# A change to a kernel

A Trainium2 kernel in raw Bass. Each change is traced through the code before it is run; then its result is given, and at the end why.

## The inputs

From the reference program:

~~~python
D_MODEL = 1024
BATCH = 1
SEQ = 128
DEPTH = 2
DEC_BATCH = 1
DEC_SEQ = 512
PAST_LEN = 128
GRID_W = 64
N_EVEN = (DEPTH + 1) // 2
N_ODD = DEPTH // 2
NORM_EPS = 1e-6
GDN_HEADS = 4
GDN_DK = 128
GDN_DV = 128
GDN_CONV_W = 5
GDN_CHUNK = 64
HY_CH = 512
HY_ORDER = 2
HY_CONV_W = 3
HY_EMB = 33
HY_BANDS = (HY_EMB - 1) // 2
HY_FILTER_HIDDEN = 64
HY_DECAY_TARGET = 1e-2
HY_SHORT_DECAY_PCT = 0.3
HY_LONG_DECAY_PCT = 1.5
GQA_HEADS = 4
GQA_KV_HEADS = 2
GQA_HEAD_DIM = 128
MLA_HEADS = 4
MLA_Q_RANK = 256
MLA_KV_RANK = 128
MLA_NOPE_DIM = 128
MLA_ROPE_DIM = 64
MLA_V_DIM = 128
ROPE_THETA = 10000.0
Q_BLOCK = 128
GDN_QK_W = GDN_HEADS * GDN_DK
GDN_W = GDN_HEADS * GDN_DV
EVEN_SPLITS = (GDN_QK_W, GDN_QK_W, GDN_W, 2 * GDN_HEADS, 2 * GDN_HEADS, GDN_W, HY_CH, HY_CH, HY_CH, HY_CH)
EVEN_IN = sum(EVEN_SPLITS)
EVEN_MIX = GDN_W + HY_CH
GQA_W = GQA_HEADS * GQA_HEAD_DIM
GQA_KV_W = GQA_KV_HEADS * GQA_HEAD_DIM
MLA_W = MLA_HEADS * MLA_V_DIM
ODD_IN = sum(ODD_SPLITS)
~~~

The reference program's inputs, by name, type and shape:

~~~text
x_prompt: float32 [1, 128, 1024]
x_sample: float32 [1, 512, 1024]
state_gdn_fwd: float32 [1, 1, 4, 128, 128]
state_gdn_bwd: float32 [1, 1, 4, 128, 128]
cache_gqa_k: float32 [1, 1, 128, 2, 128]
cache_gqa_v: float32 [1, 1, 128, 2, 128]
cache_mla_ckv: float32 [1, 1, 128, 128]
cache_mla_kpe: float32 [1, 1, 128, 64]
c: float32 [1, 1024]
c_ctx: float32 [1024]
mod_w: float32 [2, 1024, 3072]
mod_b: float32 [2, 3072]
pre_norm_g: float32 [2, 1024]
post_norm_g: float32 [2, 1024]
even_in_w: float32 [1, 1024, 4112]
gdn_conv_w: float32 [1, 5, 1536]
gdn_a_log: float32 [1, 2, 4]
gdn_dt_bias: float32 [1, 2, 4]
gdn_norm_g: float32 [1, 128]
hyena_conv_w: float32 [1, 3, 1536]
hyena_conv_b: float32 [1, 1536]
hyena_ffn_w1: float32 [1, 33, 64]
hyena_ffn_b1: float32 [1, 64]
hyena_ffn_w2: float32 [1, 64, 64]
hyena_ffn_b2: float32 [1, 64]
hyena_ffn_w3: float32 [1, 64, 2048]
hyena_sin_freq: float32 [1, 2, 64]
hyena_bias: float32 [1, 2, 512]
even_out_w: float32 [1, 1024, 1024]
odd_in_w: float32 [1, 1024, 2496]
gqa_q_norm_g: float32 [1, 128]
gqa_k_norm_g: float32 [1, 128]
mla_q_norm_g: float32 [1, 256]
mla_q_up: float32 [1, 256, 768]
mla_kv_norm_g: float32 [1, 128]
mla_kv_up: float32 [1, 128, 1024]
odd_out_w: float32 [1, 1024, 1024]
~~~

## The kernel

This version passes the check below. Parts that the changes do not touch are left out, as marked.

~~~python
import math
from contextlib import ExitStack
import numpy as np
import concourse.bass as bass
from concourse import mybir
F32 = mybir.dt.float32
I32 = mybir.dt.int32
ALU = mybir.AluOpType
ACT = mybir.ActivationFunctionType
AXX = mybir.AxisListType.X
P = 128
D = 1024
KD = D // P
LS, LP = 512, 128
NT = (LS + LP) // P
TS = LS // P
TP = TS
TOK = LS + LP
H = 4
CH = 512
EPS = 1e-6
BANKS = 8
Q0, K0, V0, AB0, ZG0, HV0, HX10, HX20, HG0 = 0, 512, 1024, 1536, 1552, 2064, 2576, 3088, 3600
GQ0, GK0, GG0, MQ0, MG0 = 0, 512, 1024, 1536, 1984
RQ, RKV, ROPE = 256, 128, 64
WC = 256
WSLOTS = 3
ZPAD = TOK + 8
CMW = TOK + 4
CMP = LS + 4
BASE = 16
LEVELS = [16, 32, 64]
GROUPS = [[0, 1], [2, 3, 4]]
CHAINS = [2 * len(g) for g in GROUPS]
EARLY = [(0, j) for j in range(8)]
LATE = [(1, j) for j in range(8)] + [(0, j) for j in range(8, 12)]
LAST = [(1, j) for j in range(8, 12)]
def row(which):
    return ("row%d.%d" % which, 1)
def col(which):
    return ("col%d.%d" % which, 1)
def with_two(name, n):
    return [(name, 3), row(LATE[n]), col(LATE[n]), row(LATE[n + 1]), col(LATE[n + 1])]
SPEC_PAIRS = [("spec%d" % n, 2) for n in range(12)]
FILLS = [("film", 2), ("vectors", 2), ("film2", 2), ("filt0", 2 * NT), row((0, 0)), ("filt1", 2 * NT),
         col((0, 0)), row((0, 1)), row((0, 2))] \
    + SPEC_PAIRS[0:2] + [col((0, 1)), col((0, 2)), row((0, 3))] + SPEC_PAIRS[2:4] + [col((0, 3)), row((0, 4))] \
    + SPEC_PAIRS[4:6] + [col((0, 4)), row((0, 5))] + SPEC_PAIRS[6:8] + [col((0, 5)), row((0, 6))] \
    + SPEC_PAIRS[8:10] + [col((0, 6)), row((0, 7))] + SPEC_PAIRS[10:12] + [col((0, 7))] \
    + [("hT0", 2 * NT)] + with_two("hv0", 0) + with_two("hv1", 2) + with_two("hx10", 4) + [("tr_hv", NT)] \
    + with_two("hx11", 6) + with_two("hx20", 8) \
    + [("tr_hx", NT), ("fft0", 10), ("hx21", 3), ("hg0", 3), ("fft0_back", 5), ("ab", 1), ("fft1", 10), ("hg1", 3),
       ("in_q0", 3), ("fft1_back", 5)] + with_two("in_q1", 10) + [
         ("in_k0", 3), ("cumsum", 1), ("tr_q", NT), ("in_k1", 3), ("in_v0", 3), ("tr_k", NT),
         ("sums01", 4), ("in_v1", 3), ("back", 2 * NT), ("keys01", 4), ("sums23", 4), ("in_z1", 3), ("sums4", 2),
         ("tr_v", NT),
         ("inv0", CHAINS[0]), ("inv0_0", 3 * CHAINS[0]), ("keys2", 2), ("inv0_1", 3 * CHAINS[0]), ("keys3", 2),
         ("inv0_2", 3 * CHAINS[0]), ("keys4", 2), ("in_z0", 3),
         ("inv1", CHAINS[1]), ("inv1_0", 3 * CHAINS[1]), ("inv1_1", 3 * CHAINS[1]), ("inv1_2", 3 * CHAINS[1]),
         ("scan", 10 * NT),
         ("gate0", 4), ("tr_o", NT), ("out0", 4 * NT),
         row(LAST[0]), row(LAST[1]), ("hT1.0", 2), row(LAST[2]), ("hT1.1", 2), row(LAST[3]), ("hT1.2", 6),
         col(LAST[0]), col(LAST[1]), col(LAST[2]), col(LAST[3]), ("in_tm", 6 * NT), ("in_g", 12), ("tr_att", 3 * NT + 1),
         ("q_nope", 5), ("q_pe", NT), ("k_nope", 6), ("v_up", NT + 1), ("tr_qpe", NT),
         ("att", 8 * 11 + 2 * 3 + 4), ("out1", 4 * NT)]
UNITS = [("sample", 0), ("sample", 1), ("sample", 2), ("sample", 3), ("prompt", 0),
         ("sample", 4), ("sample", 5), ("sample", 6), ("sample", 7), ("prompt", 4)]
def fill_starts(fills):
    start, at = {}, 0
    for name, n in fills:
        start[name] = at
        at += n
    return start
GATE_UNITS = (4, 6)
def unit_fills(at):
    table = [None] * len(UNITS)
    order = [("s", 0), ("s", 1)]
    for u in range(len(UNITS)):
        order += [("t", u)] + ([("s", u + 2)] if u + 2 < len(UNITS) else []) + [("p", u)]
    for kind, u in order:
        n = {"s": 5, "t": 5, "p": 1}[kind] if UNITS[u][0] == "sample" else 1
        table[u] = dict(table[u] or {}, **{kind: at})
        at += n
        if kind == "p" and u in GATE_UNITS:
            table[u]["g"] = at
            at += 2
    return table
def inverse_fills(start):
    sums = {0: start["sums01"], 1: start["sums01"] + 2, 2: start["sums23"], 3: start["sums23"] + 2,
            4: start["sums4"]}
    keys = {0: start["keys01"], 1: start["keys01"] + 2, 2: start["keys2"], 3: start["keys3"], 4: start["keys4"]}
    groups = []
    for n, tiles in enumerate(GROUPS):
        groups.append({"tiles": tiles, "chains": [(t, d) for t in tiles for d in range(2)], "T1": start[f"inv{n}"],
                       "levels": [start[f"inv{n}_{l}"] for l in range(len(LEVELS))]})
    return groups, sums, keys
SCAN = [TP, 0, 1, 2, 3]
NORM_ORDER = [TP, 1, 2, 0, 3]
def constants():
    f32 = np.float32
    out = {}
    out["k_ident"] = np.eye(P, dtype=f32)
    e, c = np.arange(P)[:, None], np.arange(P)[None, :]
    out["k_masks"] = np.concatenate([e <= c, e < c, e >= c, e > c], axis=1).astype(f32)
    lvl = [(e // BASE == c // BASE).astype(f32), (e % BASE == c[:, 0:BASE]).astype(f32),
           (e // BASE % 2 == 0).astype(f32), (e // BASE % 2 == 1).astype(f32), np.zeros((P, 14), f32)]
    for d in range(2):
        for b in LEVELS:
            cols = np.arange(P).reshape(-1, 2, b)[:, d, :].reshape(1, -1)
            rows = np.arange(P)[:, None]
            lvl.append(((rows // (2 * b) == cols // (2 * b)) & ((rows // b) % 2 == 1 - d)).astype(f32))
    out["k_levels"] = np.concatenate(lvl, axis=1)
    n = LS
# ... lines 114 to 144 left out
    for width in (128, ROPE):
        r = width // 2
        half = r // 2
        inv = (10000.0 ** (-np.arange(half, dtype=f32) * 2.0 / r)).astype(f32)
        cs, sn = [], []
        for where in (pos // 64, pos % 64):
            a = (where.astype(f32)[:, None] * inv[None, :]).astype(f32)
            cs += [np.cos(a), np.cos(a)]
            sn += [-np.sin(a), np.sin(a)]
# ... lines 154 to 156 left out
def program(nc, a, out, consts):
    start = fill_starts(FILLS)
    ctx = ExitStack()
    with ctx:
        def sb(name, shape, dt=F32):
            return ctx.enter_context(nc.sbuf_tensor(name, shape, dt))
        def sem(name):
            return ctx.enter_context(nc.semaphore(name))
        ps = ctx.enter_context(nc.psum_tensor("ps", [P, BANKS, 512], F32))
        ctx.enter_context(nc.allow_non_contiguous_dma("small parameter vectors"))
        hT = sb("hT", [P, KD, TOK])
# ... lines 168 to 193 left out
        def view(at, *shape):
            n = int(np.prod(shape))
            v = phase[:, at:at + n]
            if len(shape) == 1:
                return v
            names = "abcd"[:len(shape)]
            return v.rearrange(f"p ({' '.join(names)}) -> p {' '.join(names)}",
                               **{k: s for k, s in zip(names, shape)})
# ... lines 202 to 227 left out
        YP = xreg[:, 0:NT * 512].rearrange("p (t n) -> p t n", t=NT)
        YQ = xreg[:, NT * 512:2 * NT * 512].rearrange("p (t n) -> p t n", t=NT)
# ... lines 230 to 232 left out
        Uinv = view(12800, 2 * NT, 512)
        intraT = view(17920, 2 * NT, 512)
        o_acc = view(23040, NT, 512)
        levels = view(25616, 160 + 2 * 64 * len(LEVELS))
# ... lines 237 to 243 left out
        def two(ap):
            return ap.rearrange("p (d n) -> p d n", d=2)
        Tinv = [two(view(n, 1024)) for n in (0, 1024)] + [two(hflat[:, n:n + 1024]) for n in (0, 1024, 2048)]
        Xl = [two(mflat[:, n:n + 512]) for n in (0, 512)] + [two(hflat[:, n:n + 512]) for n in (3072, 3584, 4096)]
        wall = wring[:, :, :, :].rearrange("p s k c -> p (s k c)")
        LT = [two(wall[:, n:n + 1024]) for n in (0, 1024, 2048, 3072)] + [two(xs[:, 4128:5152])]
        TH = [H * len(g) for g in GROUPS]
# ... lines 251 to 256 left out
        def spread(n, e):
            v = xs[:, 2048 + 192 * e:2240 + 192 * e] if e < 10 else view(27408 + 192 * (e - 10), 192)
            return v[:, 0:BASE * TH[n]].rearrange("p (h c) -> p h c", h=TH[n])
        gm0 = [two(xs[:, n:n + 1024]) for n in (2048, 3072)]
        rr, vn, S, Sp = dec[0], dec[1], gm0[0], gm0[1]
# ... lines 262 to 276 left out
        probT = [view(7936, NT, 512), view(10496, NT, 512)]
        GE, BE, CS, EG, NEG, TOT, KDF, GL, T0, T1, T3 = range(11)
        bank_full = [sem(f"bank_full{b}") for b in range(BANKS)]
        bank_free = [sem(f"bank_free{b}") for b in range(BANKS)]
# ... lines 281 to 319 left out
        Ysum_ready = sem("Ysum_ready")
        YQ_ready = sem("YQ_ready")
        hy_done = sem("hy_done")
        g_chain = sem("g_chain")
        g_act = sem("g_act")
        g_ready = sem("g_ready")
        o_zero = sem("o_zero")
        scal_ready = sem("scal_ready")
        sq2_ready = sem("sq2_ready")
        ss_ready = sem("ss_ready")
        rinv_ready = sem("rinv_ready")
        normed = sem("normed")
        expd = sem("expd")
        masked = sem("masked")
        U1_ready = sem("U1_ready")
        kd_ready = sem("kd_ready")
        S_ready = sem("S_ready")
        osq_ready = sem("osq_ready")
        oss_ready = sem("oss_ready")
        orstd_ready = sem("orstd_ready")
        on_ready = sem("on_ready")
        diag_ready = sem("diag_ready")
        ysq_ready = sem("ysq_ready")
        yrstd_ready = sem("yrstd_ready")
        x_ready = sem("x_ready")
        z_ready = sem("z_ready")
        osum_ready = sem("osum_ready")
        oinv_ready = sem("oinv_ready")
        onorm_ready = sem("onorm_ready")
        qpe_ready = sem("qpe_ready")
        cache_out = sem("cache_out")
# ... lines 351 to 360 left out
        turned_f = [start["hT0"] + n for n in range(2 * NT)], \
            [start["hT1.%d" % min(n // 2, 2)] + (n % 2 if n < 4 else n - 4) for n in range(2 * NT)]
        inv_groups, sum_f, key_f = inverse_fills(start)
        units = unit_fills(start["att"])
        last_tr = [g["levels"][-1] + 3 * len(g["chains"]) - 1 for g in inv_groups]
        def bank(f):
            return ps[:, f % BANKS, :]
        def wait_full(eng, f):
            eng.wait_ge(bank_full[f % BANKS], f // BANKS + 1)
        def wait_free(eng, f):
            if f >= BANKS:
                eng.wait_ge(bank_free[f % BANKS], f // BANKS)
        def wait_drained(eng, f):
            eng.wait_ge(bank_free[f % BANKS], f // BANKS + 1)
        def full(f):
            return bank_full[f % BANKS]
        def free(f):
            return bank_free[f % BANKS]
        def wchunk(i):
            return wring[:, slot_of[i], :, :]
        def wait_chunk(eng, i):
            eng.wait_ge(w_landed[slot_of[i]], 16 * (slot_of[:i].count(slot_of[i]) + 1))
        def toks(t):
            return slice(t * P, t * P + P)
        def cols(t):
            return slice(t * P, t * P + P) if t < TS else slice(CMP, CMP + P)
        def halves(ap, b):
            return ap.rearrange("p (h n two b) -> p h n two b", h=H, two=2, b=b)
        def chunk_list():
# ... lines 390 to 392 left out
            def modulation_chunk(which):
                return (mod[which[0]], WC * which[1], WC, row_f[which])
# ... lines 395 to 397 left out
            for n, f in enumerate(hy_rows):
                lst.append((even, columns[n], WC, f + 2))
                if n < 5:
                    lst += [late.pop(0), late.pop(0)]
            for half, f in enumerate(hy_gates):
                lst.append((even, HG0 + WC * half, WC, f + 2))
            for j, f in enumerate(qkv_f):
                lst.append((even, (Q0, K0, V0)[j // 2] + WC * (j % 2), WC, f + 2))
                if j == 1:
                    lst += late
            lst.append((even, ZG0 + WC, WC, start["in_z1"] + 2))
            lst.append((even, ZG0, WC, start["in_z0"] + 2))
            for j in range(4):
                lst.append((a["even_out_w"][0], WC * j, WC, start["out0"] + NT * j + NT - 1))
            lst += [modulation_chunk(which) for which in LAST]
            for n, c0 in enumerate((GQ0, GQ0 + WC, GK0, GK0 + WC, MQ0, MQ0 + WC)):
                lst.append((odd, c0, WC if n < 5 else RKV + ROPE, start["in_tm"] + NT * n + NT - 1))
            for j, c0 in enumerate((GG0, GG0 + WC, MG0, MG0 + WC)):
                lst.append((odd, c0, WC, start["in_g"] + 3 * j + 2))
            for j in range(4):
                lst.append((a["odd_out_w"][0], WC * j, WC, start["out1"] + NT * j + NT - 1))
            return lst
        chunks = chunk_list()
# ... lines 421 to 423 left out
        z1_at = chunk_of[start["in_z1"] + 2]
        slot_of = [i % WSLOTS for i in range(len(EARLY))]
        evens = 0
        for _, _, _, last in chunks[len(EARLY):z1_at - 4]:
# ... lines 428 to 445 left out
            def load_chunk(i):
                w, c0, n, last = chunks[i]
                if last == start["out0"] + NT - 1:
                    wait_full(sp, last_tr[-1])
                earlier = [n_ for n_ in range(i) if slot_of[n_] == slot_of[i]]
                if earlier:
                    wait_full(sp, chunks[earlier[-1]][3])
                sp.dma_start(wchunk(i)[:, :, 0:n], w[:, c0:c0 + n].rearrange("(k p) n -> p k n", p=P))\
                  .then_inc(w_landed[slot_of[i]], 16)
# ... lines 455 to 476 left out
        def _(pool):
            steps = [0]
            def chained(ins):
                steps[0] += 1
                ins.then_inc(pool_step, 1)
                pool.wait_ge(pool_step, steps[0])
# ... lines 483 to 508 left out
            def inverse_roots(dst, src, n, ready):
                chained(nc.gpsimd.tensor_scalar(src, src, 1.0 / n, EPS, ALU.mult, ALU.add))
                nc.gpsimd.tensor_tensor(dst, src, eps[:, 2:3].broadcast_to([P, src.shape[1]]), ALU.pow)\
                    .then_inc(ready, 1)
# ... lines 513 to 522 left out
            pool.wait_ge(hy_done, 5)
            pool.dma_start(levels, consts["k_levels"]).then_inc(gdn_in, 16)
            for n, src in enumerate((q_tm, k_tm)):
                for t in range(NT):
# ... lines 527 to 543 left out
            pool.wait_ge(g_act, 2)
            pool.wait_ge(U1_ready, 2 * NT)
            def root_heads(n):
                pool.wait_ge(oss_ready, n + 1)
                st = slice(4 * NORM_ORDER[n], 4 * NORM_ORDER[n] + 4)
                inverse_roots(stat[:, 1, st], stat[:, 0, st], P, orstd_ready)
# ... lines 550 to 621 left out
        def _(act):
            steps = [0]
            def chained(ins):
                steps[0] += 1
                ins.then_inc(act_step, 1)
                act.wait_ge(act_step, steps[0])
            def square_x(layer, t):
                if layer == 0:
                    act.wait_ge(x_in, 32)
                else:
                    act.wait_ge(x_ready, t + 1)
                if t >= 1 or layer == 1:
                    act.wait_ge(sq_ready, NT * layer + t)
                nc.scalar.activation(sqs_l[layer], x[:, t, :], ACT.Square, accum_out=stat[:, 0, t:t + 1])\
                    .then_inc(sq_ready, 1)
# ... lines 637 to 646 left out
            def take_sine(layer):
                act.wait_ge(arg_ready, layer + 1)
                nc.scalar.activation(h2, h2, ACT.Sin).then_inc(sin_ready, 1)
            def take_modulation_rows(which):
                for group in (EARLY, LATE):
                    if which in group[2:]:
                        wait_full(act, col_f[group[group.index(which) - 2]])
                f = row_f[which]
                wait_full(act, f)
                nc.scalar.activation(rows_at[which], bank(f)[:, 0:WC], ACT.Copy).then_inc(free(f), 1)
# ... lines 657 to 669 left out
            def take_even(f, dst):
                wait_full(act, f)
                nc.scalar.activation(dst, bank(f), ACT.Copy).then_inc(free(f), 1)
            def scale_x(t):
                act.wait_ge(rstd_ready, t + 1)
                nc.scalar.activation(x[:, t, :], x[:, t, :], ACT.Copy, scale=stat[:, 1, t:t + 1])\
                    .then_inc(xn_ready, 1)
            act.wait_ge(taps_ready, 4)
            for o in range(2):
# ... lines 679 to 713 left out
                else:
                    scale_x(4)
            def modulate_x(layer, tiles):
                for t in tiles:
                    f = turned_f[layer][2 * t]
                    wait_full(act, f)
                    if t == 0:
                        act.wait_ge(acol_ready, layer + 1)
                    for k in range(4):
                        c = 0 if t < TS else 1
                        ins = nc.scalar.activation(hT[:, k, toks(t)], bank(f)[:, k * P:k * P + P],
                                                   ACT.Identity, bias=modc_l[layer][:, k, c:c + 1],
                                                   scale=acol_l[layer][:, k, c:c + 1])
                    ins.then_inc(free(f), 1)
            modulate_x(0, range(NT))
            def take_gates(f, m0):
                for m in range(2):
                    wait_full(act, f + m)
                    nc.scalar.activation(mix[:, m0 + m, 0:LS], bank(f + m), ACT.Silu).then_inc(free(f + m), 1)
                wait_full(act, f + 2)
                nc.scalar.activation(mix[:, m0:m0 + 2, LS:TOK],
                                     bank(f + 2)[:, 0:2 * P].rearrange("p (m n) -> p m n", m=2), ACT.Silu)\
                    .then_inc(free(f + 2), 1)
# ... lines 737 to 752 left out
            def take_turned(f0, dst):
                for t in range(NT):
                    wait_full(act, f0 + t)
                    nc.scalar.activation(dst[:, t, :], bank(f0 + t), ACT.Copy).then_inc(free(f0 + t), 1)
# ... lines 757 to 769 left out
            act.wait_ge(ab_in, 48)
            chained(nc.scalar.activation(gsm[:, T1, :, :], gsm[:, T1, :, :], ACT.Exp))
            nc.scalar.activation(gsm[:, T1, :, :], gsm[:, T1, :, :], ACT.Ln, bias=1.0)
            nc.scalar.activation(alog, alog, ACT.Exp)
            nc.scalar.activation(gsm[:, BE, :, :], ab[:, :, 8:16], ACT.Exp, scale=-1.0).then_inc(g_act, 1)
            def silu_rows(dst, n):
                for m in range(4):
                    act.wait_ge(conv_ready, n + m + 1)
                    nc.scalar.activation(dst[:, m, :], dst[:, m, :], ACT.Silu).then_inc(cm_ready, 1)
# ... lines 779 to 811 left out
            take_rows(qkv_f[5], 11)
            for t in range(NT):
                for n, dst in enumerate((qT, kT)):
                    f = start["back"] + 2 * t + n
                    wait_full(act, f)
                    nc.scalar.activation(dst[:, :, toks(t)], bank(f).rearrange("p (h c) -> p h c", h=H), ACT.Copy)\
                        .then_inc(free(f), 1)
            for t in (2, 3):
                take_decays(t)
            silu_rows(v_cm, 20)
            take_gates(start["in_z1"], 2)
            take_decays(4)
            take_turned(start["tr_v"], v_tm)
            for n, g in enumerate(inv_groups):
                chains, nch = g["chains"], len(g["chains"])
                for m, (t, d) in enumerate(chains):
                    f = g["T1"] + m
                    wait_full(act, f)
                    nc.scalar.activation(Tinv[t][:, d, :], bank(f), ACT.Copy).then_inc(free(f), 1)
                for l in range(len(LEVELS)):
                    for m, (t, d) in enumerate(chains):
                        f = g["levels"][l] + 2 * nch + m
                        wait_full(act, f)
                        nc.scalar.activation(Uinv[:, 2 * t + d, :], bank(f), ACT.Copy).then_inc(free(f), 1)
                if n == 0:
                    take_gates(start["in_z0"], 0)
            wait_drained(act, last_tr[-1])
            for d, nm in enumerate(("state_gdn_fwd", "state_gdn_bwd")):
                act.dma_start(S[:, d, :].rearrange("p (h v) -> p h v", h=H),
                              a[nm][0, 0].rearrange("h k v -> k h v")).then_inc(state_in, 16)
            def square_heads(n):
                t = NORM_ORDER[n]
                step = {TP: 0, 1: 3, 2: 3, 0: 4, 3: 4}[t]
                wait_drained(act, start["scan"] + 10 * step + 9)
                if n >= 2:
                    act.wait_ge(oss_ready, n - 1)
                nc.scalar.activation(pflat[:, (n % 2) * 512:(n % 2) * 512 + 512], o_acc[:, t, :], ACT.Square)\
                    .then_inc(osq_ready, 1)
            for n in range(NT):
                square_heads(n)
            def take_gate_rows(f0, n, layer):
                for i in range(n, n + 2):
                    f = f0 + i - n
                    wait_full(act, f)
                    nc.scalar.activation(gb_l[layer][:, i // 2, (i % 2) * 512:(i % 2) * 512 + 512], bank(f), ACT.Copy)\
                        .then_inc(free(f), 1)
# ... lines 858 to 980 left out
            def take_probT(u):
                kind, h = UNITS[u]
                for k in range(5 if kind == "sample" else 1):
                    f = units[u]["t"] + k
                    wait_full(act, f)
                    nc.scalar.activation(probT[u % 2][:, k, :], bank(f), ACT.Copy).then_inc(free(f), 1)
# ... lines 987 to 996 left out
        def _(pe):
            def mm(o, l, r, first=True, last=True):
                return nc.tensor.matmul(o, l, r, start=first, stop=last)
            idn = ident[:, :]
            def keep_busy(f, n):
                wait_free(pe, f)
                for _ in range(n):
                    mm(bank(f), idn, masks[:, :])
            def spread_gates(f0, ns, diag, ready):
                pe.wait_ge(diag_ready, ready)
                for i, n in enumerate(ns):
                    f = f0 + i
                    wait_free(pe, f)
                    for k in range(4):
                        ins = mm(bank(f)[:, k * P:k * P + P], ones, diag[:, 4 * (n % (diag.shape[1] // 4)) + k, :])
                    ins.then_inc(full(f), 1)
            def gather_modulation(which):
                f = row_f[which]
                wait_free(pe, f)
                pe.wait_ge(scond_ready, 2)
                i = chunk_of[f]
                wait_chunk(pe, i)
                for k in range(KD):
                    q = 32 * (k % 4)
                    ins = nc.tensor.matmul(bank(f)[q:q + 32, 0:WC], scond[:, k, :], wchunk(i)[:, k, :],
                                           start=k < 4, stop=k >= 4, tile_position=(0, q))
                ins.then_inc(full(f), 1)
            def turn_modulation(which):
                f = col_f[which]
                wait_free(pe, f)
                wait_drained(pe, row_f[which])
                for m in range(2):
                    ins = nc.tensor.transpose(bank(f)[:, m * P:m * P + P], rows_at[which][:, m * P:m * P + P], idn)
                ins.then_inc(full(f), 1)
# ... lines 1031 to 1106 left out
            def project_cm(f, pair=()):
# ... lines 1108 to 1110 left out
                for m in range(2):
# ... lines 1112 to 1117 left out
                    if m == 0 and pair:
                        gather_modulation(pair[0])
                        waiting.append(pair[0])
                wait_free(pe, f + 2)
                for m in range(2):
# ... lines 1123 to 1126 left out
                if pair:
                    gather_modulation(pair[1])
                    waiting.append(pair[1])
            def turn4(f, src):
                wait_free(pe, f)
                for h in range(H):
                    ins = nc.tensor.transpose(bank(f)[:, h * P:h * P + P], src(h), idn)
                ins.then_inc(full(f), 1)
# ... lines 1135 to 1137 left out
            def parity_cols(t):
                at = 2 * P * (t % 2) + t // 2
                return slice(at, at + 2 * P - 1, 2) if t < TS else cols(t)
            def turn_hyena(n):
                pe.wait_ge(conv_ready, 4 * n + 4)
                for t in range(NT):
                    turn4(tr_hy[n] + t, lambda m: cm[:, n, m, parity_cols(t)])
# ... lines 1145 to 1151 left out
            for o in range(2):
# ... lines 1153 to 1178 left out
                Y = [[YP[:, 0, :], YP[:, 1, :], Ydiff[:, 2, :], Ydiff[:, 3, :]],
# ... lines 1180 to 1216 left out
            def project_qkv(j):
                project_cm(qkv_f[j], LATE[10:12] if j == 1 else ())
            def sum_decays(t):
                for d in range(2):
                    f = sum_f[t] + d
                    wait_free(pe, f)
                    for h in range(H):
                        ins = mm(bank(f)[:, h * P:h * P + P],
                                 gsm[:, GE, t, 4 * d + h:4 * d + h + 1].broadcast_to([P, P]),
                                 masks[:, 2 * d * P:2 * d * P + P])
                    ins.then_inc(full(f), 1)
            def key_products(t):
                for m, other in enumerate((kT, qT)):
                    f = key_f[t] + m
                    wait_free(pe, f)
                    for h in range(H):
                        ins = mm(bank(f)[:, h * P:h * P + P], kT[:, h, toks(t)], other[:, h, toks(t)])
                    ins.then_inc(full(f), 1)
            def turn_cm(f0, src, ready):
                pe.wait_ge(cm_ready, ready)
                for t in range(NT):
                    turn4(f0 + t, lambda m: src[:, m, cols(t)])
            project_qkv(1)
            project_qkv(2)
# ... lines 1241 to 1251 left out
            turn_cm(start["tr_k"], cm[:, 1, :, :], 8)
            keep_busy(sum_f[0], 5)
            sum_decays(0)
            sum_decays(1)
            project_qkv(5)
            keep_busy(start["back"], 4)
            for t in range(NT):
                for n, src in enumerate((q_tm, k_tm)):
                    pe.wait_ge(normed, 2 * t + n + 1)
                    turn4(start["back"] + 2 * t + n, lambda h: src[:, t, h * P:h * P + P])
            for t in (0, 1):
                wait_drained(pe, start["back"] + 2 * t + 1)
                key_products(t)
            sum_decays(2)
            sum_decays(3)
            project_cm(start["in_z1"])
            sum_decays(4)
            keep_busy(start["tr_v"], 2)
            turn_cm(start["tr_v"], v_cm, 12)
            wait_drained(pe, start["back"] + 2 * NT - 1)
            for g in inv_groups:
                chains, nch = g["chains"], len(g["chains"])
                keep_busy(g["T1"], 5 if g is inv_groups[1] else 3)
                for n, (t, d) in enumerate(chains):
                    pe.wait_ge(U1_ready, 2 * t + d + 1)
                    turn4(g["T1"] + n, lambda h: Uinv[:, 2 * t + d, h * P:h * P + P])
                for l, b in enumerate(LEVELS):
                    fl = g["levels"][l]
                    for n, (t, d) in enumerate(chains):
                        wait_drained(pe, g["T1"] + n if l == 0 else g["levels"][l - 1] + nch + n)
                        wait_free(pe, fl + n)
                        Tv = halves(Tinv[t][:, d, :], b)
                        for h in range(H):
                            ins = mm(bank(fl + n)[:, h * 64:h * 64 + 64], LT[t][:, d, h * P:h * P + P],
                                     Tv[:, h, :, d, :])
                        ins.then_inc(full(fl + n), 1)
                    for n, (t, d) in enumerate(chains):
                        if l > 0:
                            wait_drained(pe, g["levels"][l - 1] + 2 * nch + n)
                        wait_drained(pe, fl + n)
                        wait_free(pe, fl + nch + n)
                        for h in range(H):
                            ins = mm(bank(fl + nch + n)[:, h * 64:h * 64 + 64],
                                     Uinv[:, 2 * t + d, h * P:h * P + P], Xl[t][:, d, h * 64:h * 64 + 64])
                        ins.then_inc(full(fl + nch + n), 1)
                    for n, (t, d) in enumerate(chains):
                        wait_drained(pe, fl + nch + n)
                        turn4(fl + 2 * nch + n, lambda h: Tinv[t][:, d, h * P:h * P + P])
                    if g is inv_groups[0]:
                        key_products(GROUPS[1][l])
                if g is inv_groups[0]:
                    project_cm(start["in_z0"])
            wait_drained(pe, last_tr[-1])
            for i, s in enumerate(SCAN):
                fs = start["scan"] + 10 * i
                St = Sp if s == TP else S
                tt = [s, s if s == TP else TS - 1 - s]
                for d in range(2):
                    if i > 1:
                        wait_drained(pe, fs - 4 + d)
                    elif d == 0:
                        pe.wait_ge(S_ready, 1)
                        if i == 1:
# ... lines 1315 to 1325 left out
                for d in range(2):
                    wait_drained(pe, fs + d)
                    wait_free(pe, fs + 4 + d)
                    for h in range(H):
                        ins = mm(bank(fs + 4 + d)[:, h * P:h * P + P], Uinv[:, 2 * tt[d] + d, h * P:h * P + P],
                                 rr[:, d, h * P:h * P + P])
                    ins.then_inc(full(fs + 4 + d), 1)
# ... lines 1333 to 1347 left out
            for n, t in enumerate(NORM_ORDER):
                keep_busy(start["tr_o"] + n, 1)
                pe.wait_ge(on_ready, n + 1)
                turn4(start["tr_o"] + n, lambda h: o_acc[:, t, h * P:h * P + P])
            def project_out(base):
                for j in range(4):
                    i = chunk_of[base + NT * j + NT - 1]
                    wait_chunk(pe, i)
                    for t in range(NT):
                        f = base + NT * j + t
                        wait_free(pe, f)
                        for k in range(KD):
                            ins = mm(bank(f)[:, 0:WC], mix[:, k, toks(t)], wchunk(i)[:, k, :], k == 0, k == KD - 1)
                        ins.then_inc(full(f), 1)
            pe.wait_ge(hy_done, 5)
            wait_drained(pe, start["tr_o"] + NT - 1)
            project_out(start["out0"])
            turn_x(1, lambda t: xn[:, t, :])
            for which in LAST:
                turn_modulation(which)
# ... lines 1368 to 1383 left out
            for t in range(NT + 1):
                f = start["tr_att"] + 3 * t
                if t < NT:
                    pe.wait_ge(onorm_ready, t + 1)
                    turn4(f, lambda h: ztm[:, t, h // 2, (h % 2) * P:(h % 2) * P + P])
                    turn4(f + 1, lambda h: ztm[:, t, 2 + h // 2, (h % 2) * P:(h % 2) * P + P])
                    wait_free(pe, f + 2)
# ... lines 1391 to 1448 left out
                def product(o, h, q, keys):
                    if h < 4:
                        return mm(o, oq[:, h, q], ok[:, h // 2, keys])
                    mm(o, qnT[:, h - 4, q], knT[:, h - 4, keys], True, False)
                    return mm(o, qpT[:, h - 4, q], kpT[:, keys], False, True)
# ... lines 1454 to 1466 left out
            def turn_probabilities(u):
                kind, h0 = UNITS[u]
                f = units[u]["t"]
                if u == 0:
                    keep_busy(f, 5)
                pe.wait_ge(prob_ready, 4 * u + 4)
                n = 5 if kind == "sample" else 1
                for k in range(n):
                    turn4(f + k, lambda g: prob[u % 2][:, g, k * P:k * P + P])
# ... lines 1476 to 1481 left out
                def vals(h, t):
                    return v_all[:, t, (h // 2) * P:(h // 2) * P + P] if h < 4 else vm[:, t, (h - 4) * P:(h - 3) * P]
# ... lines 1484 to 1505 left out
        def _(dve):
            steps = [0]
            def chained(ins):
                steps[0] += 1
                ins.then_inc(dve_step, 1)
                dve.wait_ge(dve_step, steps[0])
            tt, ts, stt = nc.vector.tensor_tensor, nc.vector.tensor_scalar, nc.vector.scalar_tensor_tensor
            def heads(ap):
                return ap.rearrange("p (h c) -> p h c", h=H)
            def mark(ins):
                steps[0] += 1
                ins.then_inc(dve_step, 1)
                return steps[0]
# ... lines 1519 to 1537 left out
            nc.vector.memset(h2[64:128, 0:1], 0.0)
            nc.vector.memset(h2[64:128, LS:LS + 1], 0.0).then_inc(h2_ready, 1)
            def take_modulation(which):
                layer, j = which
                f = col_f[which]
                to = modc_l[layer][:, 2 * j:2 * j + 2, :]
                wait_full(dve, f)
                nc.vector.tensor_reduce(to, bank(f)[:, 0:2 * P].rearrange("p (m q c) -> p m c q", m=2, q=4)[:, :, 0:2, :],
                                        AXX, ALU.add).then_inc(free(f), 1)
                wait_drained(dve, f)
                tt(to, to, vec1[:, 24 * layer + 2 * j:24 * layer + 2 * j + 2].unsqueeze(2).broadcast_to([P, 2, 2]),
                   ALU.add).then_inc(mod_ready, 1)
                modulated.append(which)
                dve.wait_ge(mod_ready, len(modulated))
            modulated = []
            dve.wait_ge(window_in, 16 * 3)
# ... lines 1554 to 1566 left out
            def scale_factors(layer):
                stt(acol_l[layer][:, :, :], modc_l[layer][:, 8:16, :], 1.0,
                    vec1[:, 48 + 8 * layer:56 + 8 * layer].unsqueeze(2).broadcast_to([P, KD, 2]),
                    ALU.add, ALU.mult).then_inc(acol_ready, 1)
            def gate_factors(layer):
                tt(gcol_l[layer][:, :, :], modc_l[layer][:, 16:24, :],
                   vec1[:, 64 + 8 * layer:72 + 8 * layer].unsqueeze(2).broadcast_to([P, KD, 2]),
                   ALU.mult).then_inc(acol_ready, 1)
            def take_spectra(fs, p, q, mid=None):
# ... lines 1576 to 1587 left out
                tt(q[:, 0, :], q[:, 0, :], bank(o_q), ALU.add).then_inc(free(o_q), 1)
            def pair(tiles, kt):
                return tiles[:, kt:kt + 3:2, :]
            for n in range(12):
# ... lines 1592 to 1599 left out
            scale_factors(0)
            nc.vector.memset(pad[:, :, :], 0.0).then_inc(pad_zero, 1)
            def modulate_x(layer):
                for t in range(NT):
                    f = turned_f[layer][2 * t + 1]
                    wait_full(dve, f)
                    for k in range(4, KD):
                        c = 0 if t < TS else 1
                        ins = ts(hT[:, k, toks(t)], bank(f)[:, (k - 4) * P:(k - 4) * P + P],
                                 acol_l[layer][:, k, c:c + 1], modc_l[layer][:, k, c:c + 1], ALU.mult, ALU.add)
                    ins.then_inc(free(f), 1)
# ... lines 1611 to 1627 left out
            def convolve_hyena(n):
                convolve(hy_rows[n], 3, 60 + 4 * (n // 2), 96 + 4 * (n // 2),
                         (cm[:, 0, :, :], cm[:, 1, :, :], hy_x2)[n // 2], 2 * (n % 2))
# ... lines 1631 to 1707 left out
            chained(ts(gsm[:, T1, :, :], gsm[:, T0, :, :], -1.0, None, ALU.mult))
            tt(gsm[:, T1, :, :], gsm[:, T0, :, :], gsm[:, T1, :, :], ALU.min).then_inc(g_chain, 1)
            dve.wait_ge(g_act, 1)
            chained(stt(gsm[:, GE, :, :], gsm[:, T0, :, :], 0.0, gsm[:, T1, :, :], ALU.max, ALU.add))
            stt(gsm[:, GE, :, :], gsm[:, GE, :, :], -1.0, alog.unsqueeze(1).broadcast_to([P, NT, 8]),
                ALU.mult, ALU.mult).then_inc(g_ready, 1)
            chained(ts(gsm[:, BE, :, :], gsm[:, BE, :, :], 1.0, None, ALU.add))
            chained(nc.vector.reciprocal(gsm[:, BE, :, :], gsm[:, BE, :, :]))
            def convolve_qkv(j):
                convolve(qkv_f[j], 5, 4 * (j // 2), None,
                         (cm[:, 0, :, :], cm[:, 1, :, :], v_cm)[j // 2], 2 * (j % 2))
            def sum_heads(n):
                for t in range(NT):
                    i = NT * n + t
                    dve.wait_ge(sq2_ready, i + 1)
                    dst = stat[:, 0, 4 * t:4 * t + 4] if n == 0 else gsm[:, T3, t, 0:4]
                    nc.vector.tensor_reduce(dst, heads(mflat[:, (i % 2) * 512:(i % 2) * 512 + 512]), AXX, ALU.add)\
                        .then_inc(ss_ready, 1)
            convolve_qkv(0)
# ... lines 1727 to 1733 left out
            for d in range(2):
                nc.vector.tensor_copy(gsm[:, CS, :, 4 * d:4 * d + 4],
                                      bank(f)[:, 20 * d:20 * d + 20].rearrange("p (t h) -> p t h", t=NT))
            nc.vector.tensor_copy(gsm[:, TOT, :, :], bank(f)[:, 40:80].rearrange("p (t h) -> p t h", t=NT))\
                .then_inc(free(f), 1)
            wait_drained(dve, f)
# ... lines 1740 to 1753 left out
            def take_keys(t):
                f = key_f[t]
                wait_full(dve, f)
                for d in range(2):
                    dve.wait_ge(masked, 2 * t + d + 1)
                    for h in range(H):
                        ins = stt(LT[t][:, d, h * P:h * P + P], bank(f)[:, h * P:h * P + P],
                                  gsm[:, BE, t, 4 * d + h:4 * d + h + 1], intraT[:, 2 * t + d, h * P:h * P + P],
                                  ALU.mult, ALU.mult)
                ins.then_inc(free(f), 1)
                wait_full(dve, f + 1)
                wait_drained(dve, f)
                for d in range(2):
                    iv = intraT[:, 2 * t + d, :]
                    ins = tt(iv, bank(f + 1), iv, ALU.mult)
                ins.then_inc(free(f + 1), 1)
            def invert_blocks(n):
                tiles, th = GROUPS[n], TH[n]
                for i, t in enumerate(tiles):
                    wait_drained(dve, key_f[t])
                    for q in range(0, P, 32):
# ... lines 1775 to 1778 left out
                chained(stt(near[n], strip[n][:, :, 0:BASE], low_half, near[n], ALU.mult, ALU.add))
                ins = nc.vector.tensor_copy(bases[n], unit16.unsqueeze(1).broadcast_to([P, 2 * th, BASE]))
                for e in range(BASE):
                    ins = nc.vector.stream_shuffle(spread(n, e), near[n], [e] * BASE + [BASE + e] * BASE)
                done = [mark(ins)] * 2
                for s_ in range(BASE - 1):
                    made = []
                    for d in range(2):
                        e = s_ if d == 0 else BASE - 1 - s_
                        later = slice(e + 1, BASE) if d == 0 else slice(0, e)
                        w = BASE - 1 - s_
                        dve.wait_ge(dve_step, done[d])
                        made.append(mark(tt(part[n][d][:, :, 0:w], base[n][d][:, :, e:e + 1].broadcast_to([P, th, w]),
                                            spread(n, e)[:, :, later], ALU.mult)))
                    for d in range(2):
                        e = s_ if d == 0 else BASE - 1 - s_
                        later = slice(e + 1, BASE) if d == 0 else slice(0, e)
                        w = BASE - 1 - s_
                        dve.wait_ge(dve_step, made[d])
                        done[d] = mark(tt(base[n][d][:, :, later], base[n][d][:, :, later], part[n][d][:, :, 0:w],
                                          ALU.subtract))
                dve.wait_ge(dve_step, done[1])
                for i, t in enumerate(tiles):
                    for d in range(2):
                        tt(Uinv[:, 2 * t + d, :].rearrange("p (h k c) -> p h k c", h=H, c=BASE),
                           base[n][d][:, H * i:H * i + H, :].unsqueeze(2).broadcast_to([P, H, P // BASE, BASE]),
                           block_mask.rearrange("p (k c) -> p k c", c=BASE).unsqueeze(1)
                           .broadcast_to([P, H, P // BASE, BASE]), ALU.mult).then_inc(U1_ready, 1)
            def merge_level(g, l):
                chains, nch = g["chains"], len(g["chains"])
                fl, b = g["levels"][l], LEVELS[l]
                for m, (t, d) in enumerate(chains):
                    wait_full(dve, fl + m)
                    at = 160 + 64 * (len(LEVELS) * d + l)
                    stt(Xl[t][:, d, :].rearrange("p (h c) -> p h c", h=H),
                        bank(fl + m)[:, 0:256].rearrange("p (h c) -> p h c", h=H), -1.0,
                        levels[:, at:at + 64].unsqueeze(1).broadcast_to([P, H, 64]), ALU.mult, ALU.mult)\
                        .then_inc(free(fl + m), 1)
                for m, (t, d) in enumerate(chains):
                    f = fl + nch + m
                    wait_full(dve, f)
                    Tv = halves(Tinv[t][:, d, :], b)[:, :, :, d, :]
                    tt(Tv, Tv, bank(f)[:, 0:256].rearrange("p (h n b) -> p h n b", h=H, b=b), ALU.add)\
                        .then_inc(free(f), 1)
            dve.wait_ge(gdn_in, 16)
            for t in GROUPS[0]:
                take_keys(t)
            invert_blocks(0)
            for l in range(len(LEVELS)):
                merge_level(inv_groups[0], l)
                take_keys(GROUPS[1][l])
            invert_blocks(1)
            for l in range(len(LEVELS)):
                merge_level(inv_groups[1], l)
            wait_full(dve, last_tr[-1])
            nc.vector.memset(Sp[:, :, :], 0.0).then_inc(S_ready, 1)
            dve.wait_ge(S_ready, 1)
            dve.wait_ge(o_zero, 1)
            def sum_squares(n):
                dve.wait_ge(osq_ready, n + 1)
                st = slice(4 * NORM_ORDER[n], 4 * NORM_ORDER[n] + 4)
                nc.vector.tensor_reduce(stat[:, 0, st], heads(pflat[:, (n % 2) * 512:(n % 2) * 512 + 512]), AXX,
                                        ALU.add).then_inc(oss_ready, 1)
            def norm_heads(n):
                t = NORM_ORDER[n]
                dve.wait_ge(orstd_ready, n + 1)
                tt(heads(o_acc[:, t, :]), heads(o_acc[:, t, :]),
                   stat[:, 1, 4 * t:4 * t + 4].unsqueeze(2).broadcast_to([P, H, P]), ALU.mult).then_inc(on_ready, 1)
# ... lines 1847 to 1852 left out
                def sc(which, d, h):
                    return gsm[:, which, tl[d], 4 * d + h:4 * d + h + 1]
# ... lines 1855 to 1903 left out
            def post_norm(layer, t):
                dve.wait_ge(yrstd_ready, NT * layer + t + 1)
                chained(stt(y[:, t, :], y[:, t, :], yst[:, 1, t:t + 1], gb_l[layer][:, 0 if t < TS else 1, :],
                            ALU.mult, ALU.mult))
                tt(x[:, t, :], x[:, t, :], y[:, t, :], ALU.add).then_inc(x_ready, 1)
# ... lines 1909 to 1928 left out
                def split(ap, heads_):
                    return ap.rearrange("p (h a two b) -> p h a two b", h=heads_, a=2, two=2, b=b)
                def table(ap, i):
                    return ap.rearrange("p (a two b) -> p a two b", a=2, two=2, b=b)[:, :, i, :]\
                        .unsqueeze(1).broadcast_to([P, n, 2, b])
# ... lines 1934 to 1955 left out
            for t in range(NT):
                f = start["tr_att"] + 3 * t
                wait_full(dve, f)
                nc.vector.tensor_copy(oq[:, :, toks(t)], heads(bank(f))).then_inc(free(f), 1)
            for t in range(TS):
                wait_drained(dve, start["q_pe"] + t)
# ... lines 1962 to 1993 left out
            def gate_output(u):
                kind, h = UNITS[u]
                f = units[u]["p"]
                wait_full(dve, f)
                if kind == "sample":
                    tt(mix[:, h, 0:LS], bank(f), mix[:, h, 0:LS], ALU.mult).then_inc(free(f), 1)
                else:
                    tt(mix[:, h:h + 4, LS:TOK], heads(bank(f)), mix[:, h:h + 4, LS:TOK], ALU.mult).then_inc(free(f), 1)
# ... lines 2002 to 2012 left out
_INS = ['x_prompt', 'x_sample', 'state_gdn_fwd', 'state_gdn_bwd', 'cache_gqa_k', 'cache_gqa_v', 'cache_mla_ckv',
# ... lines 2014 to 2017 left out
_OUTS = [('y_prompt', (1, LP, D)), ('y_sample', (1, LS, D)), ('new_gdn_fwd', (1, 1, H, P, P)),
         ('new_gdn_bwd', (1, 1, H, P, P)), ('new_gqa_k', (1, 1, LP, 2, P)), ('new_gqa_v', (1, 1, LP, 2, P)),
         ('new_mla_ckv', (1, 1, LP, RKV)), ('new_mla_kpe', (1, 1, LP, ROPE))]
def kernel(**inputs):
# ... lines 2022 to 2025 left out
    for name in _INS:
        v = np.ascontiguousarray(inputs[name])
        arrays[f"in_{name}"] = v
        ins[name] = nc.dram_tensor(f"in_{name}", v.shape, mybir.dt.from_np(v.dtype), kind="ExternalInput").ap()
    for name, v in constants().items():
        arrays[name] = v
        tables[name] = nc.dram_tensor(name, v.shape, F32, kind="ExternalInput").ap()
    for name, shape in _OUTS:
        outs[name] = nc.dram_tensor(f"out_{name}", shape, F32, kind="ExternalOutput").ap()
# ... lines 2035 to 2038 left out
~~~

## The check

Each version is built for the chip and then run in the instruction-level simulator with its race detector on. The run must end, and the outputs must be finite and agree with the reference within bounds. A version can fail by a data race, a semaphore race, a deadlock, NaN or inf, wrong values, a read of memory that it has not written, or a refusal by the build. The simulator fills memory that was never written with NaN and refuses most reads of bytes that still belong to an earlier tile.

## Change 1, to the kernel above

~~~diff
--- before.py
+++ after.py
@@ -54,9 +54,9 @@
          ("in_k0", 3), ("cumsum", 1), ("tr_q", NT), ("in_k1", 3), ("in_v0", 3), ("tr_k", NT),
          ("sums01", 4), ("in_v1", 3), ("back", 2 * NT), ("keys01", 4), ("sums23", 4), ("in_z1", 3), ("sums4", 2),
          ("tr_v", NT),
-         ("inv0", CHAINS[0]), ("inv0_0", 3 * CHAINS[0]), ("keys2", 2), ("inv0_1", 3 * CHAINS[0]), ("keys3", 2),
+         ("inv0_0", 2 * CHAINS[0]), ("keys2", 2), ("inv0_1", 3 * CHAINS[0]), ("keys3", 2),
          ("inv0_2", 3 * CHAINS[0]), ("keys4", 2), ("in_z0", 3),
-         ("inv1", CHAINS[1]), ("inv1_0", 3 * CHAINS[1]), ("inv1_1", 3 * CHAINS[1]), ("inv1_2", 3 * CHAINS[1]),
+         ("inv1_0", 2 * CHAINS[1]), ("inv1_1", 3 * CHAINS[1]), ("inv1_2", 3 * CHAINS[1]),
          ("scan", 10 * NT),
          ("gate0", 4), ("tr_o", NT), ("out0", 4 * NT),
          row(LAST[0]), row(LAST[1]), ("hT1.0", 2), row(LAST[2]), ("hT1.1", 2), row(LAST[3]), ("hT1.2", 6),
@@ -91,8 +91,7 @@
     keys = {0: start["keys01"], 1: start["keys01"] + 2, 2: start["keys2"], 3: start["keys3"], 4: start["keys4"]}
     groups = []
     for n, tiles in enumerate(GROUPS):
-        groups.append({"tiles": tiles, "chains": [(t, d) for t in tiles for d in range(2)], "T1": start[f"inv{n}"],
-                       "levels": [start[f"inv{n}_{l}"] for l in range(len(LEVELS))]})
+        groups.append({"tiles": tiles, "chains": [(t, d) for t in tiles for d in range(2)], "levels": [start[f"inv{n}_{l}"] for l in range(len(LEVELS))]})
     return groups, sums, keys
 SCAN = [TP, 0, 1, 2, 3]
 NORM_ORDER = [TP, 1, 2, 0, 3]
@@ -332,6 +331,8 @@
         expd = sem("expd")
         masked = sem("masked")
         U1_ready = sem("U1_ready")
+        T1_ready = sem("T1_ready")
+        U2_ready = sem("U2_ready")
         kd_ready = sem("kd_ready")
         S_ready = sem("S_ready")
         osq_ready = sem("osq_ready")
@@ -824,11 +825,7 @@
             take_turned(start["tr_v"], v_tm)
             for n, g in enumerate(inv_groups):
                 chains, nch = g["chains"], len(g["chains"])
-                for m, (t, d) in enumerate(chains):
-                    f = g["T1"] + m
-                    wait_full(act, f)
-                    nc.scalar.activation(Tinv[t][:, d, :], bank(f), ACT.Copy).then_inc(free(f), 1)
-                for l in range(len(LEVELS)):
+                for l in range(1, len(LEVELS)):
                     for m, (t, d) in enumerate(chains):
                         f = g["levels"][l] + 2 * nch + m
                         wait_full(act, f)
@@ -1271,14 +1268,14 @@
             wait_drained(pe, start["back"] + 2 * NT - 1)
             for g in inv_groups:
                 chains, nch = g["chains"], len(g["chains"])
-                keep_busy(g["T1"], 5 if g is inv_groups[1] else 3)
-                for n, (t, d) in enumerate(chains):
-                    pe.wait_ge(U1_ready, 2 * t + d + 1)
-                    turn4(g["T1"] + n, lambda h: Uinv[:, 2 * t + d, h * P:h * P + P])
+                keep_busy(g["levels"][0], 5 if g is inv_groups[1] else 3)
                 for l, b in enumerate(LEVELS):
                     fl = g["levels"][l]
                     for n, (t, d) in enumerate(chains):
-                        wait_drained(pe, g["T1"] + n if l == 0 else g["levels"][l - 1] + nch + n)
+                        if l == 0:
+                            pe.wait_ge(T1_ready, 2 * t + d + 1)
+                        else:
+                            wait_drained(pe, g["levels"][l - 1] + nch + n)
                         wait_free(pe, fl + n)
                         Tv = halves(Tinv[t][:, d, :], b)
                         for h in range(H):
@@ -1286,7 +1283,9 @@
                                      Tv[:, h, :, d, :])
                         ins.then_inc(full(fl + n), 1)
                     for n, (t, d) in enumerate(chains):
-                        if l > 0:
+                        if l == 1:
+                            pe.wait_ge(U2_ready, 2 * t + d + 1)
+                        elif l > 1:
                             wait_drained(pe, g["levels"][l - 1] + 2 * nch + n)
                         wait_drained(pe, fl + n)
                         wait_free(pe, fl + nch + n)
@@ -1294,7 +1293,7 @@
                             ins = mm(bank(fl + nch + n)[:, h * 64:h * 64 + 64],
                                      Uinv[:, 2 * t + d, h * P:h * P + P], Xl[t][:, d, h * 64:h * 64 + 64])
                         ins.then_inc(full(fl + nch + n), 1)
-                    for n, (t, d) in enumerate(chains):
+                    for n, (t, d) in enumerate(chains if l > 0 else ()):
                         wait_drained(pe, fl + nch + n)
                         turn4(fl + 2 * nch + n, lambda h: Tinv[t][:, d, h * P:h * P + P])
                     if g is inv_groups[0]:
@@ -1804,6 +1803,8 @@
                            base[n][d][:, H * i:H * i + H, :].unsqueeze(2).broadcast_to([P, H, P // BASE, BASE]),
                            block_mask.rearrange("p (k c) -> p k c", c=BASE).unsqueeze(1)
                            .broadcast_to([P, H, P // BASE, BASE]), ALU.mult).then_inc(U1_ready, 1)
+                        dve.wait_ge(U1_ready, 2 * t + d + 1)
+                        nc.vector.transpose(Tinv[t][:, d, :], Uinv[:, 2 * t + d, :]).then_inc(T1_ready, 1)
             def merge_level(g, l):
                 chains, nch = g["chains"], len(g["chains"])
                 fl, b = g["levels"][l], LEVELS[l]
@@ -1820,6 +1821,9 @@
                     Tv = halves(Tinv[t][:, d, :], b)[:, :, :, d, :]
                     tt(Tv, Tv, bank(f)[:, 0:256].rearrange("p (h n b) -> p h n b", h=H, b=b), ALU.add)\
                         .then_inc(free(f), 1)
+                    if l == 0:
+                        wait_drained(dve, f)
+                        nc.vector.transpose(Uinv[:, 2 * t + d, :], Tinv[t][:, d, :]).then_inc(U2_ready, 1)
             dve.wait_ge(gdn_in, 16)
             for t in GROUPS[0]:
                 take_keys(t)
~~~

### Trace

**Step 1. The hunks in order.**
- FILLS: `inv0` (4 fills) and `inv1` (6) go. `inv0_0` shrinks from 12 to 8 and `inv1_0` from 18 to 12.
- `inverse_fills`: key `T1` goes.
- Semaphores `T1_ready` and `U2_ready` are new.
- ACT: the copies bank to `Tinv` go, and the `Uinv` copies start at l = 1.
- PE: the turns of `Uinv` go and `keep_busy` moves to `levels[0]`. Level 0 waits on `T1_ready`, the second product of level 1 waits on `U2_ready`, and the third loop is skipped at l = 0.
- DVE `invert_blocks`: waits on `U1_ready`, then transposes `Uinv` into `Tinv`.
- DVE `merge_level`: at l = 0, after the drain, transposes `Tinv` into `Uinv`.

**Step 2. Do the fills still match?**
Group 0 has nch = 4. PE fills fl..fl+3 and fl+4..fl+7, 8 in all, and DVE frees the same 8 in `merge_level`. Group 1 has nch = 6: 12 filled, 12 freed. Level 1 and 2 keep 3·nch, with ACT freeing fl+2·nch+m. Later fills move by -8 after group 0 and by -20 after `inv1_0`, so banks move by 4 there. `bank`, `full` and `free` all derive from f, so printed users follow. `keep_busy(levels[0])` waits for the bank and increments nothing; the first real product there is on the same engine, with start set. The counts agree.

**Step 3. Is a 32×32 transpose enough?**
The Trainium skill's page on VectorE says its transpose yields independent 32×32 blocks. `Uinv` is the 16-wide bases times `block_mask`, which keeps `e // BASE == c // BASE`. Its nonzeros sit in 16×16 diagonal blocks, inside the 32×32 diagonal blocks, and P = 128 makes four blocks per head column group. Swapping within blocks equals a full transpose of each head; off-diagonal blocks hold zeros, which stay zeros. After level 0, b = 16, the mask `rows // 32 == cols // 32` keeps `Xl` within 32-blocks. The product of a 16-block-diagonal matrix with it stays there as well, so `Tinv` is 32-block diagonal. The second transpose is also exact. At l = 1 blocks reach 64, and there the PE transpose remains. Values close. Both operands are SBUF, F32, 128 by 512, both divisible by 32.

**Step 4. Semaphore values.**
`invert_blocks(0)` runs (0,0), (0,1), (1,0), (1,1), so `U1_ready` goes 1..4 and the wait `2 * t + d + 1` is 1..4. `T1_ready` follows it. Group 1 gives 5..10. `merge_level` walks the same chains, so `U2_ready` is 1..4 and then 5..10. Each has one incrementing engine. PE's last waits, 10 and 10, are met. Nothing in DVE level 0 needs the removed third loop, so no cycle appears.

**Step 5. New same-engine dependences.**
The skill warns that a DVE read after a DVE write needs a semaphore. `dve.wait_ge(U1_ready, 2 * t + d + 1)` supplies it for the first transpose, and `wait_drained(dve, f)` for the second. The second overwrites `Uinv`, which PE read as weights for fill f; `wait_full(dve, f)` came after that product completed. At l = 1 the ACT write of `Uinv` follows a PE turn that lies behind `U2_ready`. Those close.

**Step 6. What did the removed ACT copy protect in `Tinv`?**
Its places are `view(0)`, `view(1024)` for tiles 0 and 1, and `hflat[:, n:n + 1024]` at 0, 1024, 2048 for tiles 2, 3, 4. The definition of `hflat` is left out. Its name, beside `mflat`, and its range up to 4608 fit the flattened `hT` of KD·TOK = 5120 columns. `project_cm` is partly left out too; it projects the fills `in_z1` and `in_z0` from the modulated activations held in `hT`.

Before, the order on PE was: group 0, `project_cm(start["in_z0"])`, then `turn4(g["T1"] + n, ...)` of group 1. ACT waited for that turn to be full before writing `Tinv[2]`. As the skill states that matmuls complete in program order, the write came after the projection's reads of `hT`.

**Step 7. The same for the new writer.**
DVE runs `merge_level(inv_groups[0], 2)`, `take_keys(4)`, `invert_blocks(1)`. Its latest printed PE wait is `wait_full(dve, f + 1)` for `keys4`. PE issues `key_products(GROUPS[1][2])`, which is `keys4`, before `project_cm(start["in_z0"])`. So the PE events DVE has seen all precede the projection. Inside `invert_blocks(1)` the printed waits are `wait_drained(dve, key_f[t])`, `dve_step` and `U1_ready`. None comes from `in_z0`: its fills are freed by ACT in `take_gates`, and DVE waits on none of them.

Does `U1_ready` help? DVE increments it itself. Does `T1_ready` help? It holds PE after the write, not DVE before it. Thus `nc.vector.transpose(Tinv[2][:, 0, :], ...)` writes columns 0..511 of `hflat`, that is `hT[:, 0, 0:512]`, with no order against PE reading `hT` for `in_z0`, which includes the k = 0 slice for the sample tokens. The 15 elimination rounds make it late, but length is no order. Lines 1775-1778 are left out; nothing printed gives them a wait on this projection.

**Step 8. Does the layout support that reading?**
Group 0 has `Xl` in `mflat[:, 0:1024]`, the part of `mix` that `take_gates(start["in_z0"], 0)` later fills. Group 1 has both `Tinv` and `Xl` in `hflat`, usable only once the last projection is through. That is consistent with `hflat` being `hT`. `Xl` of group 1 stays safe: DVE writes it after `wait_full(dve, fl + m)`, a fill behind `in_z0` on PE.

**Step 9. Group 0.**
`Tinv[0]` at `view(0)` loses its order after the `tr_v` turns and `take_turned` in the same way; DVE has only seen `keys01`. What lives there is left out, so this is only a further possible overlap.

**Step 10. Weighing.**
Counts, values and semaphores hold. The fault expected is the write of group 1's `Tinv` into `hT` while PE may still read it for `in_z0`; the removed turn had ordered ACT's write, and DVE's has no such wait. The forecast is a data race, with the unseen `hflat` definition and `invert_blocks` lines as the remaining doubt.

Verdict before the run: it fails with a data race (chance of passing: 14 in 100).

### Result

The version failed with a data race.

~~~text
RaceCondition: Single-core race (core 0)
WRITE(hT) without proper synchronization with prior op READ(hT) which is PE instruction #1296, but this WRITE is only synchronized with PE instructions through #1287.
Prior Instruction I-3385 :  PE Matmult wait:S[bank_free1]>=33 out=[dt.float32@ps_set+512:[[4096, 128], [1, 512]]] in=[dt.float32@hT_set:[[5120, 128], [1, 512]], dt.float32@wring_set+4224:[[6144, 128], [1, 128]]] start_tensor_calc=True stop_tensor_calc=False tile_size=(128, 128) tile_position=(0, 0) 
Current Instruction I-6732 : DVE StreamTranspose wait:S[U1_ready]>=5 out=[dt.float32@hT_set:[[5120, 128], [1, 512]]] in=[dt.float32@phase_set+14848:[[28704, 128], [1, 512]]]  update:S[T1_ready]++1
~~~

## Trying a fix

Step 7 found it. PE #1296 is the `in_z0` product into fill 265 (bank 1, count 33), reading `hT[:, 0, 0:512]`; DVE's `U1_ready` >= 5 transpose overwrites those bytes. DVE needs PE's last `in_z0` fill, 266, before any group 1 transpose; elimination may precede it.

~~~diff
--- before.py
+++ after.py
@@ -1798,4 +1798,6 @@
                                           ALU.subtract))
                 dve.wait_ge(dve_step, done[1])
+                if n == 1:
+                    wait_full(dve, start["in_z0"] + 2)
                 for i, t in enumerate(tiles):
                     for d in range(2):
~~~

Fill 266 sits in bank 2, so DVE waits for count 34; matmuls complete in order, so all `in_z0` reads of `hT` are over before `Tinv[2]`, `Tinv[3]` or `Tinv[4]` is written. PE needs only `keys4` drained from DVE by then, so no cycle appears. Group 0's transposes preceded the reported write without a report. What remains is a later fault hidden by this one, such as a left-out user of fixed banks, now moved by 4. Chance of passing: 86 in 100.

The patched version passed the check.

The run confirms the cure: with the wait on fill 266 the check passes; the patched version was not run on a chip. The forecast's "PE needs only `keys4` drained from DVE by then" is false: `in_z0` reuses the banks of fills 256 to 258, so PE needs 256 and 257 drained by DVE and 258 by ACT. DVE's two drains come before `invert_blocks(1)` in its program, and ACT's copy of 258 waits on nothing in it, so these make no cycle. Given up: overlapping the projection with group 1's `Uinv` expansion.

## Why change 1 failed

The deciding rule comes from the Trainium skill's overview: engines are ordered only by semaphores, and unsynced access to the same memory is a real hazard. Before the change, ACT's `wait_full(act, f)` on group 1's `inv1` turn, issued by PE after the projection, held back the `Tinv` write. The change dropped both. A chip could project overwritten activations if the projection ran late.

The trace in hindsight. The forecast was right. Step 7 decided it, building on step 6. Steps 6 to 8 rested on the left-out definition of `hflat`, and step 7 also on left-out lines of `invert_blocks`; the message settles that the write lands in hT and that no unseen wait orders the pair. Step 9 raised a possible overlap of `Tinv[0]` in group 0, with its buffers left out. The patched version keeps that path, since its wait stands only under `if n == 1:`, and the detector reported nothing there.

To carry over. When a write into a reused buffer moves to another engine, find the last accesses of that buffer on every other engine and the wait, or chain of waits, by which the new writer follows each. A semaphore that only the writer increments gives no such order.
